# A change to a kernel

A Trainium2 kernel in Tile. Each change is traced through the code before it is run; then its result is given, and at the end why.

## The inputs

From the reference program:

~~~python
D_MODEL = 1024
BATCH = 1
SEQ = 2048
DEPTH = 1
N_MIXERS = 2
N_MEM = 256
MIX_WIDTH = D_MODEL
MEM_HEADS = 4
MEM_WIDTH = MIX_WIDTH // 4
MEM_HEAD_DIM = MEM_WIDTH // MEM_HEADS
MAIN_WIDTH = MIX_WIDTH - MEM_WIDTH
MLA_HEADS = 12
QK_NOPE = 64
QK_ROPE = 32
V_HEAD = MAIN_WIDTH // MLA_HEADS
Q_LORA = (3 * D_MODEL) // 8
KV_LORA = D_MODEL // 4
ROPE_THETA = 10000.0
Q_BLOCK = 128
FNET_GROUPS = 4
FNET_GROUP_DIM = MAIN_WIDTH // FNET_GROUPS
EPS = 1e-6
MLA_IN = Q_LORA + KV_LORA + QK_ROPE + MEM_WIDTH + MIX_WIDTH
FNET_IN = MAIN_WIDTH + MEM_WIDTH + MIX_WIDTH
kernel_name = "hybrid_mla_fnet_memory_encoder"
_drawn_inputs = setup_inputs
def setup_inputs(seed: int = 0) -> dict:
    key = jax.random.key(seed)
    ks = jax.random.split(key, 24)
    f32 = jnp.float32
    def w(k, shape, fan_in):
        return jax.random.normal(k, shape, f32) * (fan_in ** -0.5)
    def gain(k, n):
        return 1.0 + 0.02 * jax.random.normal(k, (n,), f32)
    x = jax.random.normal(ks[0], (BATCH, SEQ, D_MODEL), f32)
    mem = jax.random.normal(ks[1], (BATCH, N_MEM, D_MODEL), f32)
    offsets = jax.random.randint(ks[2], (BATCH, 1), 0, 1024, dtype=jnp.int32)
    positions = (jnp.arange(SEQ, dtype=jnp.int32)[None, :] + offsets).astype(jnp.int32)
    return {
        "x": x,
        "mem": mem,
        "positions": positions,
        "norm_g_l0": gain(ks[3], D_MODEL),
        "w_in_l0": w(ks[4], (D_MODEL, MLA_IN), D_MODEL),
        "q_norm_g_l0": gain(ks[5], Q_LORA),
        "kv_norm_g_l0": gain(ks[6], KV_LORA),
        "w_uq_l0": w(ks[7], (Q_LORA, MLA_HEADS * (QK_NOPE + QK_ROPE)), Q_LORA),
        "w_ukv_l0": w(ks[8], (KV_LORA, MLA_HEADS * (QK_NOPE + V_HEAD)), KV_LORA),
        "mem_norm_g_l0": gain(ks[9], D_MODEL),
        "w_mem_kv_l0": w(ks[10], (D_MODEL, 2 * MEM_WIDTH), D_MODEL),
        "w_out_l0": w(ks[11], (MIX_WIDTH, D_MODEL), MIX_WIDTH),
        "norm_g_l1": gain(ks[12], D_MODEL),
        "w_in_l1": w(ks[13], (D_MODEL, FNET_IN), D_MODEL),
        "w_fnet_l1": w(ks[14], (FNET_GROUPS, FNET_GROUP_DIM, FNET_GROUP_DIM), FNET_GROUP_DIM),
        "mem_norm_g_l1": gain(ks[15], D_MODEL),
        "w_mem_kv_l1": w(ks[16], (D_MODEL, 2 * MEM_WIDTH), D_MODEL),
        "w_out_l1": w(ks[17], (MIX_WIDTH, D_MODEL), MIX_WIDTH),
        "final_norm_g": gain(ks[18], D_MODEL),
    }
def setup_inputs(seed=0):
    import zlib
    import numpy as np
    out = dict(_drawn_inputs(seed))
    spreads = {}
    factors = {'norm_g_l0': 8.0,
     'q_norm_g_l0': 8.0,
     'kv_norm_g_l0': 8.0,
     'mem_norm_g_l0': 8.0,
     'final_norm_g': 2.903}
    for name, (base, spread) in spreads.items():
        noise = np.random.default_rng([zlib.crc32(name.encode()), seed]).standard_normal(out[name].shape)
        drawn = base * np.exp(spread * noise) if base else spread * noise
        out[name] = __import__('jax').numpy.asarray(drawn.astype(out[name].dtype))
    for name, factor in factors.items():
        out[name] = (out[name] * factor).astype(out[name].dtype)
    return out
~~~

## The kernel

This version passes the check below. Parts that the changes do not touch are left out, as marked.

~~~python
from contextlib import ExitStack
import concourse.bass as bass
import concourse.tile as tile
from concourse import mybir
from concourse.masks import make_identity
from concourse._compat import with_exitstack
F16 = mybir.dt.float16
F32 = mybir.dt.float32
BF16 = mybir.dt.bfloat16
I32 = mybir.dt.int32
AF = mybir.ActivationFunctionType
ALU = mybir.AluOpType
AX = mybir.AxisListType
PSUM = bass.MemoryType.PSUM
P = 128
SEQ = 2048
DM = 1024
NT = SEQ // P
NK = DM // P
NMEM = 256
HEADS = 12
NPAIR = HEADS // 2
NOPE = 64
ROPE = 32
QKD = NOPE + ROPE
VD = 64
MHEADS = 4
QL = 384
KVL = 256
QMEM = 256
NW1 = QL + KVL + ROPE + QMEM
HW1 = NW1 // 2
NPT = NT // 2
GATE = 1024
EPS = 1e-6
CH = 512
NCH = SEQ // CH
TPC = CH // P
WS = 64.0
IWS = 1.0 / WS
XS = 16.0
XW = 1.0 / (XS * WS)
BS = 1.0 / 16.0
WO_AT = [(40 + (8 + 8 * i) // 16, (8 + 8 * i) % 16, f, i) for i in range(8) for f in (0, 1)]
WO_AT += [(43 + (24 + 6 * i) // 16, (24 + 6 * i) % 16, f, i) for i in range(8) for f in (0, 2)]
LN16 = 2.772588722239781
SC_MLA = 1.0 / float(96.0 ** 0.5)
SC_MEM = 1.0 / 8.0
MROW = 64.0
INV_FREQ = [1.0, 0.5623413324356079, 0.3162277638912201, 0.17782793939113617,
# ... lines 51 to 53 left out
PI = 3.141592653589793
TWO_PI_PARTS = [6.28125, 0.0019354820251464844, -1.7484555314695172e-07]
MAGIC = 12582912.0
@with_exitstack
def kernel_body(ctx: ExitStack, tc: tile.TileContext, a, out: bass.AP):
# ... lines 59 to 63 left out
    sb = ctx.enter_context(tc.tile_pool(name="sb", bufs=1))
    ps = ctx.enter_context(tc.tile_pool(name="ps", bufs=1, space=PSUM))
    pin = [False]
    class Ordered:
        def __init__(self, eng):
            self.eng = eng
        def __getattr__(self, name):
            f = getattr(self.eng, name)
            def g(*args, **kw):
                ins = f(*args, **kw)
                if pin[0]:
                    tc.keep_in_program_order(ins)
                return ins
            return g
    vec, act, gps = Ordered(nc.vector), Ordered(nc.scalar), Ordered(nc.gpsimd)
    dram = ctx.enter_context(tc.tile_pool(name="dram", bufs=1, space=bass.MemoryType.DRAM))
    TAGS = {"B": 29, "V": 4, "W1": 9, "cn": 4, "st": 4, "sm": 2,
            "sc": 3, "m": 3, "pv": 2}
    cnt = [0]
    def T(tag, shape, dt):
        cnt[0] += 1
        return sb.tile(shape, dt, tag=tag, bufs=TAGS[tag], name=f"{tag}_{cnt[0]}")
    def PT(tag):
        cnt[0] += 1
        return ps.tile([P, 512], F32, tag=tag, bufs=TAGS[tag], name=f"ps_{tag}_{cnt[0]}")
    strict = [False]
    def mm(o, lhsT, rhs, start, stop):
        ins = nc.tensor.matmul(o, lhsT, rhs, start=start, stop=stop, skip_group_check=True)
        if strict[0]:
            tc.keep_in_program_order(ins)
        return ins
    def transpose(o, i):
        ins = nc.tensor.transpose(o, i, ident)
        if strict[0]:
            tc.keep_in_program_order(ins)
    def stt(o, i0, s, i1, op0, op1):
        vec.scalar_tensor_tensor(out=o, in0=i0, scalar=s, in1=i1, op0=op0, op1=op1)
    def tsc(o, i, s1, s2, op0, op1):
        vec.tensor_scalar(out=o, in0=i, scalar1=s1, scalar2=s2, op0=op0, op1=op1)
    def acopy(o, i, scale=1.0):
        act.activation(o, i, AF.Copy, scale=scale)
    def evac_hilo(hi, lo, p, scale=1.0):
        acopy(hi, p, scale)
        if scale == 1.0:
            vec.tensor_tensor(lo, p, hi, op=ALU.subtract)
        else:
            stt(lo, p, scale, hi, ALU.mult, ALU.subtract)
    mhalf = sb.tile([P, 2], F32, name="mhalf")
    gps.memset(mhalf, -0.5)
    warm = T("st", [P, 1], F32)
    act.activation(warm, mhalf[:, 0:1], AF.Sin)
    ident = sb.tile([P, P], F32, name="ident")
    make_identity(nc, ident)
    ident16 = sb.tile([P, P], F16, name="ident16")
    vec.tensor_copy(ident16, ident)
    ctab = sb.tile([P, NT, 16], F32, name="ctab")
    stab = sb.tile([P, NT, 16], F32, name="stab")
    cqT = sb.tile([P, 2, 3, SEQ], F16, tag="cq", bufs=1, name="cqT")
    ckvT = sb.tile([P, 2, 2, SEQ], F16, tag="ckv", bufs=1, name="ckvT")
    def load(o, i):
        tc.keep_in_program_order(nc.sync.dma_start(o, i))
    def rsqrt(v, r, t):
        gps.tensor_tensor(r, v, mhalf[:, 0:v.shape[-1]], op=ALU.pow)
        if v.shape[-1] == 1:
            stt(t, v, r, r, ALU.mult, ALU.mult)
        else:
            vec.tensor_tensor(t, r, r, op=ALU.mult)
            vec.tensor_tensor(t, t, v, op=ALU.mult)
        tsc(t, t, -0.5, 1.5, ALU.mult, ALU.add)
        vec.tensor_tensor(r, r, t, op=ALU.mult)
    def rms_rows(src, junk, n, scale=1.0):
        st = T("st", [P, 4], F32)
        act.activation(junk, src, AF.Square, scale=scale, accum_out=st[:, 0:1])
        tsc(st[:, 1:2], st[:, 0:1], 1.0 / n, EPS, ALU.mult, ALU.add)
        rsqrt(st[:, 1:2], st[:, 2:3], st[:, 3:4])
        return st[:, 2:3]
    def row_norm(xn):
        hT = T("B", [P, 2, NK, P], F16)
        r = rms_rows(xn, hT[:, 0].rearrange("p k t -> p (k t)").bitcast(BF16), DM)
        vec.tensor_scalar(out=xn, in0=xn, scalar1=r, scalar2=None, op0=ALU.mult)
        return hT
    def row_T(xn, hT, scale=1.0):
        for hf in range(2):
            pt = PT("m")
            for k in range(4):
                kk = hf * 4 + k
                transpose(pt[:, k * P:(k + 1) * P], xn[:, kk * P:(kk + 1) * P])
            p3 = pt.rearrange("p (k t) -> p k t", k=4)
            evac_hilo(hT[:, 0, hf * 4:hf * 4 + 4, :], hT[:, 1, hf * 4:hf * 4 + 4, :], p3, scale)
    def split_w(hi, lo, src, s=WS):
        acopy(hi, src, s)
        stt(lo, src, s, hi, ALU.mult, ALU.subtract)
    def rope(t1, t2, c, s, pa, pb, pc):
        gps.tensor_tensor(pa, t1, c, op=ALU.mult)
        gps.tensor_tensor(pb, t2, s, op=ALU.mult)
        gps.tensor_tensor(pc, t1, s, op=ALU.mult)
        gps.tensor_tensor(t1, pa, pb, op=ALU.subtract)
        gps.tensor_tensor(pa, t2, c, op=ALU.mult)
        gps.tensor_tensor(t2, pa, pc, op=ALU.add)
    gcol = sb.tile([P, 2 * NK], F32, name="gcol")
    nc.sync.dma_start(gcol, a["gcols"])
    junk = sb.tile([P, QL], BF16, name="junk")
    raws = {}
    W1r = {}
    def load_xT(t):
        raws[t] = T("B", [P, DM], F32)
        load(raws[t], a["xT"][t])
    def load_w1(k):
        W1r[k] = T("B", [P, NW1], F32)
        load(W1r[k], w_in[k * P:(k + 1) * P, 0:NW1])
    KORD = (0, 4, 1, 5, 2, 6, 3, 7)
    load_w1(0)
    load_xT(0)
    load_w1(4)
    load_xT(1)
    for k in KORD[2:]:
        load_w1(k)
    load_xT(2)
    load_xT(3)
    gc = T("cn", [P, QL + KVL], F32)
    load(gc[:, 0:QL], a["q_norm_g_l0"].partition_broadcast(P))
    load(gc[:, QL:QL + KVL], a["kv_norm_g_l0"].partition_broadcast(P))
    posi = T("cn", [P, 2 * NT], F32)
    load(posi[:, 0:NT].bitcast(I32), a["posT"])
    load(posi[:, NT:NT + 16], a["inv_freq"].partition_broadcast(P))
    gx = sb.tile([P, NK], F32, name="gx")
    vec.tensor_scalar(out=gx, in0=gcol[:, 0:NK], scalar1=XS, scalar2=None, op0=ALU.mult)
    vec.tensor_scalar(out=gcol, in0=gcol, scalar1=WS, scalar2=None, op0=ALU.mult)
    rt = sb.tile([P, NT, 3], F32, name="rt")
    def stats(t):
        xs = T("V", [P, DM], F32)
        load(xs, x[t * P:(t + 1) * P, :])
        r = rms_rows(xs, xs, DM)
        gps.tensor_scalar(out=rt[:, t, 0:1], in0=r, scalar1=XW, scalar2=None, op0=ALU.mult)
    def make_tables():
        w = T("cn", [P, 560], F32)
        fr = posi[:, NT:NT + 16]
        posc = w[:, 16:32]
        vec.tensor_copy(posc, posi[:, 0:NT].bitcast(I32))
        angf = w[:, 32:288]
        kf = w[:, 288:544]
        a3 = angf.rearrange("p (t f) -> p t f", t=NT)
        vec.tensor_tensor(a3, posc.unsqueeze(2).to_broadcast([P, NT, 16]),
                                fr.unsqueeze(1).to_broadcast([P, NT, 16]), op=ALU.mult)
        tsc(kf, angf, 1.0 / (2.0 * PI), MAGIC, ALU.mult, ALU.add)
        vec.tensor_scalar(out=kf, in0=kf, scalar1=-MAGIC, scalar2=None, op0=ALU.add)
        for c in TWO_PI_PARTS:
            stt(angf, kf, -c, angf, ALU.mult, ALU.add)
        tsc(angf, angf, PI, -PI, ALU.min, ALU.max)
        act.activation(stab.rearrange("p t f -> p (t f)"), angf, AF.Sin)
# ... lines 214 to 217 left out
    def hilo(dst, src, eng):
        acopy(dst[0], src)
        eng.tensor_tensor(dst[1], src, dst[0], op=ALU.subtract)
        return dst
    def gain(xr):
        x3 = xr.rearrange("p (k t) -> p k t", k=NK)
        vec.tensor_tensor(x3, x3, gx.unsqueeze(2).to_broadcast([P, NK, P]), op=ALU.mult)
    def scale(xr):
        acopy(xr, xr, XS)
    def x_steps(i, pre):
        o = ops[i] = {}
        H = DM // 2
        def sub(out, i0, i1, op=ALU.subtract):
            gps.tensor_tensor(out, i0, i1, op=op)
        def two(name, src, eng):
            w = T("W1", [P, 2, H], F16)
            o[name] = hilo((w[:, 0], w[:, 1]), src, eng)
        def first():
            x0, x1 = raws[2 * i], raws[2 * i + 1]
            pre(x0)
            pre(x1)
        hs = []
        def second():
            x0, x1 = raws.pop(2 * i), raws.pop(2 * i + 1)
            w = T("B", [P, 2, DM], F16)
            hilo((w[:, 0], w[:, 1]), x0, vec)
            o["A11"] = (w[:, 0, 0:H], w[:, 1, 0:H])
            o["A12"] = (w[:, 0, H:DM], w[:, 1, H:DM])
            hs.extend((x0[:, 0:H], x0[:, H:DM], x1[:, 0:H], x1[:, H:DM]))
            two("A22", hs[3], vec)
        def third():
            x0a, x0b, x1a, x1b = hs
            sub(x1b, x1a, x1b, ALU.add)
            sub(x1a, x1a, x0a)
            sub(x0a, x0a, x1b)
            two("S2", x0a, vec)
            sub(x0b, x0b, x0a, ALU.add)
            two("S3", x1a, gps)
            two("S1", x1b, gps)
            two("S4", x0b, gps)
        return [first, second, third]
    def prod_mm(ps_, i, an, wn, start, stop, blk, cols=None, js=range(4), fill=None):
        hi, lo = ops[i][an]
        for j in js:
# ... lines 262 to 265 left out
            if cols is None:
                o = ps_[:, 0:wh.shape[-1]]
            else:
                o, wh, wl = ps_[:, cols], wh[:, cols], wl[:, cols]
            mm(o, lo[:, js_], wh, start and j == 0, False)
# ... lines 271 to 274 left out
    def w1(name, j, hl):
        return W1b[(name, j)][:, hl, :]
    def w1_row(k):
        t = T("B", [P, 2, 2, HW1], F16)
        r2 = W1r[k].rearrange("p (b c) -> p b c", b=2)
        acopy(t[:, :, 0], r2, gcol[:, k:k + 1])
        stt(t[:, :, 1], r2, gcol[:, k:k + 1], t[:, :, 0], ALU.mult, ALU.subtract)
        for b in range(2):
            W1b[("B%d%d" % (1 + k // 4, 1 + b), k % 4)] = t[:, b]
    def w1_split(name, j, dst, src, eng):
        W1b[(name, j)] = dst
        hilo((dst[:, 0], dst[:, 1]), src, eng)
    w1h, w1t = {}, {}
    def w1_sum(n, j):
        g, gg = gcol[:, j:j + 1], gcol[:, j + 4:j + 5]
        if n == 0:
            r1, r2 = W1r[j], W1r[j + 4]
            w1h[j] = (r1[:, 0:HW1], r1[:, HW1:NW1], r2[:, 0:HW1], r2[:, HW1:NW1])
            w1t[j] = T("B", [P, 2, 2, HW1], F16)
        b11, b12, b21, b22 = w1h[j]
        if n == 0:
            gps.tensor_tensor(b11, b12, b11, op=ALU.subtract)
            acopy(b22, b22, gg)
        elif n == 1:
            stt(b12, b12, g, b22, ALU.mult, ALU.subtract)
            stt(b22, b11, g, b22, ALU.mult, ALU.subtract)
            acopy(w1t[j][:, 0, 0], b22)
        elif n == 2:
            W1b[("T2", j)] = d = w1t[j][:, 0]
            vec.tensor_tensor(d[:, 1], b22, d[:, 0], op=ALU.subtract)
        elif n == 3:
            if j % 2 == 0:
                w1t["T3"] = T("B", [P, 2, 2, HW1], F16)
            w1_split("T3", j, w1t["T3"][:, j % 2], b12, vec)
        elif n == 4:
            d = W1b[("T1", j)] = w1t[j][:, 1]
            acopy(d[:, 0], b11, g)
            stt(d[:, 1], b11, g, d[:, 0], ALU.mult, ALU.subtract)
        else:
            stt(b21, b21, gg, b22, ALU.mult, ALU.add)
            w1_split("T4", j, W1b[("B12", j)], b21, gps)
    A = {}
    def a_tile(c, j):
        if (c, j) not in A:
            A[(c, j)] = T("B", [P, TPC, 256], F32)
        return A[(c, j)]
    rows = {}
    H1 = HW1
    CR = NW1 - QMEM - HW1
    def qrow(t):
        return a_tile(t // TPC, 3)[:, t % TPC, :]
    def c11(i, X):
        acopy(rows[2 * i][:, 0:H1], X[:, 0:H1])
    def c_right(t, Z):
        r = rows[t]
        vec.tensor_tensor(r[:, H1:H1 + CR], r[:, H1:H1 + CR], Z[:, 0:CR], op=ALU.add)
        vec.tensor_tensor(qrow(t), r[:, H1 + CR:NW1], Z[:, CR:H1], op=ALU.add)
    def c21(i, Y):
        r = rows[2 * i + 1]
        vec.tensor_tensor(r[:, 0:H1], r[:, 0:H1], Y[:, 0:H1], op=ALU.add)
    def p1(i, X):
        rows[2 * i] = T("B", [P, NW1], F32)
        rows[2 * i + 1] = T("B", [P, NW1], F32)
        acopy(rows[2 * i + 1][:, 0:H1], X[:, 0:H1])
    def u_(i, t, Y):
        vec.tensor_tensor(rows[t][:, H1:NW1], Y[:, 0:H1], rows[2 * i + 1][:, 0:H1], op=ALU.add)
    krT = [None]
    def post_a(t):
        r = rows[t]
        st = T("st", [P, 8], F32)
        act.activation(junk, r[:, 0:QL], AF.Square, scale=rt[:, t, 0:1], accum_out=st[:, 0:1])
        act.activation(junk[:, 0:KVL], r[:, QL:QL + KVL], AF.Square, scale=rt[:, t, 0:1], accum_out=st[:, 1:2])
        tsc(st[:, 2:3], st[:, 0:1], 1.0 / QL, EPS, ALU.mult, ALU.add)
        tsc(st[:, 3:4], st[:, 1:2], 1.0 / KVL, EPS, ALU.mult, ALU.add)
        rsqrt(st[:, 2:4], st[:, 4:6], st[:, 6:8])
        vec.tensor_scalar(out=st[:, 4:6], in0=st[:, 4:6], scalar1=rt[:, t, 0:1], scalar2=None, op0=ALU.mult)
        stt(r[:, 0:QL], r[:, 0:QL], st[:, 4:5], gc[:, 0:QL], ALU.mult, ALU.mult)
        stt(r[:, QL:QL + KVL], r[:, QL:QL + KVL], st[:, 5:6], gc[:, QL:QL + KVL], ALU.mult, ALU.mult)
        kr = r[:, QL + KVL:QL + KVL + ROPE]
        acopy(kr, kr, rt[:, t, 0:1])
        sm = T("sm", [P, 3, 16], F32)
        rope(kr[:, 0:16], kr[:, 16:32], ctab[:, t, :], stab[:, t, :], sm[:, 0], sm[:, 1], sm[:, 2])
    def post_b(t):
        cn = rows.pop(t)
        kr = cn[:, QL + KVL:QL + KVL + ROPE]
        p1 = PT("m")
        for j in range(3):
            transpose(p1[:, j * P:(j + 1) * P], cn[:, j * P:(j + 1) * P])
        p2 = PT("m")
        for j in range(2):
            transpose(p2[:, j * P:(j + 1) * P], cn[:, QL + j * P:QL + (j + 1) * P])
        transpose(p2[0:ROPE, 2 * P:3 * P], kr)
        sl = slice(t * P, (t + 1) * P)
        evac_hilo(cqT[:, 0, :, sl], cqT[:, 1, :, sl], p1[:, 0:QL].rearrange("p (j t) -> p j t", j=3))
        evac_hilo(ckvT[:, 0, :, sl], ckvT[:, 1, :, sl], p2[:, 0:KVL].rearrange("p (j t) -> p j t", j=2))
        khi, klo = krT
        evac_hilo(khi[NOPE:QKD, sl], klo[NOPE:QKD, sl], p2[0:ROPE, 2 * P:3 * P])
# ... lines 372 to 375 left out
    def load_mem(m):
        memT[m] = T("B", [P, DM], F32)
        load(memT[m], mem[m * P:(m + 1) * P, :])
    def mem_T(m):
        xn = memT[m]
        memT[m] = row_norm(xn)
        row_T(xn, memT[m])
    def load_wmem(h, q):
        wf = T("V", [P, 4, QMEM], F32)
        src = a["w_mem_kv_l0"][q * 512:(q + 1) * 512, h * QMEM:(h + 1) * QMEM]
        load(wf, src.rearrange("(k p) c -> p k c", p=P))
        wt = T("B", [P, 4, 2, QMEM], F16)
        for i in range(4):
            kk = NK + q * 4 + i
            split_w(wt[:, i, 0], wt[:, i, 1], wf[:, i, :], gcol[:, kk:kk + 1])
        wms.setdefault(h, []).append(wt)
    def wsl(k, h, hl, lo, n):
        return wms[h][k // 4][:, k % 4, hl, lo:lo + n]
    def mem_acc(h, q):
# ... lines 395 to 402 left out
        for k in range(q * 4, q * 4 + 4):
            for m in range(2):
                mT = memT[m]
                for i in range(2):
# ... lines 407 to 411 left out
                    elif i == 0:
# ... lines 413 to 415 left out
                        st = k == 0
                    else:
                        continue
                    for n, (l, r) in enumerate(terms):
                        mm(o, l, r, st and n == 0, k == NK - 1 and n == 2)
        if q == 1:
            for i in range(2):
                if h == 0:
                    for j in range(2):
                        evac_hilo(kmem[0][0:NOPE, i, j, 0, :], kmem[0][0:NOPE, i, j, 1, :],
                                  pp[i][j * 64:(j + 1) * 64, 0:NMEM], IWS)
                else:
                    p3 = pp[i][:, 0:QMEM].rearrange("p (h d) -> p h d", h=MHEADS)
                    evac_hilo(vmem[0][:, i, :, VD:2 * VD], vmem[0][:, i, :, 0:VD], p3, IWS)
    class Group:
        pass
    def max_steps(g):
# ... lines 433 to 436 left out
        def part(qt, kb):
            def f():
                if g.mcol is None:
                    g.mcol = T("st", [P, TPC, nkb], F32)
                pm = PT("m")
                mm(pm[:, 0:w], g.qhi[0:g.kd, qt * P:(qt + 1) * P], g.khi(kb * w, w), True, True)
                vec.tensor_reduce(g.mcol[:, qt, kb:kb + 1], pm[:, 0:w], axis=AX.X, op=ALU.max)
            return f
        def fin():
            mr = T("st", [P, TPC], F32)
            if nkb > 1:
                vec.tensor_reduce(mr, g.mcol, axis=AX.X, op=ALU.max)
            else:
                vec.tensor_copy(mr, g.mcol.rearrange("p a b -> p (a b)"))
            mh = T("st", [P, TPC], F16)
            tsc(mh, mr, 1.0 / MROW, -LN16 / (g.scale * MROW), ALU.mult, ALU.add)
            pr = PT("m")
            for qt in range(TPC):
                mm(pr[g.dim:g.dim + 1, qt * P:(qt + 1) * P], mh[:, qt:qt + 1], ident16, qt == 0, qt == TPC - 1)
            acopy(g.qhi[g.dim:g.dim + 1, :], pr[g.dim:g.dim + 1, :])
# ... lines 457 to 462 left out
    def scores(g, u):
# ... lines 464 to 466 left out
        kh1 = g.khi(u * P, P, g.dim + 1 - g.kd)
        mm(s, kl, g.qhi[0:g.kd, :], True, False)
        mm(s, kh, g.qlo[0:g.kd, :], False, False)
        mm(s, kh1, g.qhi[0:g.dim + 1, :], False, True)
        phl, pf = g.alloc()
        if pf is None:
            pf = s
        cast = g.last and u % 2 == 0
        if not cast:
            act.activation(phl[:, 0, :], s, AF.Exp, scale=g.scale)
        act.activation(pf, s, AF.Exp, scale=g.scale)
        if cast:
            vec.tensor_copy(phl[:, 0, :], pf)
        eng = gps if (g.pool_every and ucount[0] % g.pool_every == 0) else vec
        ucount[0] += 1
        eng.tensor_tensor(phl[:, 1, :], pf, phl[:, 0, :], op=ALU.subtract)
        g.p[u] = phl
    def pv(g, u):
        if u == 0:
            g.pv = [PT(g.pvtag), PT(g.pvtag)]
        phl = g.p.pop(u)
        last = u == g.nkeys // P - 1
        vl, vh = g.v(u)
        W = 2 * VD + 1
        for qt in range(TPC):
            o = g.pv[qt // 2]
            b = (qt % 2) * W
            mm(o[:, b:b + W], phl[:, 0, qt * P:(qt + 1) * P], vl, u == 0 and qt % 2 == 0, False)
            mm(o[:, b + VD:b + W], phl[:, 1, qt * P:(qt + 1) * P], vh, False, last)
    def norm_pair(o3):
        sm = T("sm", [P, 2, VD], F32)
        rc = T("st", [P, 2, 1], F32)
        acopy(sm, o3[:, :, 0:VD])
        vec.reciprocal(rc, o3[:, :, 2 * VD:2 * VD + 1])
        vec.tensor_tensor(sm, o3[:, :, VD:2 * VD], sm, op=ALU.add)
        return [(j, sm[:, j, :], rc[:, j, :]) for j in range(2)]
    def evac(g):
        W = 2 * VD + 1
        for i in range(2):
            o3 = g.pv[i][:, 0:2 * W].rearrange("p (q w) -> p q w", q=2)
            at = a_tile(g.c, g.col // 256)
            for j, sm, r in norm_pair(o3):
                vec.tensor_scalar(out=at[:, i * 2 + j, g.col % 256:g.col % 256 + VD], in0=sm, scalar1=r,
                                        scalar2=None, op0=ALU.mult)
    LAG = 3
    class Stream:
        def __init__(self):
            self.pending = []
        def unit(self, g, u):
            scores(g, u)
            self.pending.append((g, u))
            if len(self.pending) > LAG:
                self.pop()
        def pop(self):
            g, u = self.pending.pop(0)
            pv(g, u)
            if u == g.nkeys // P - 1:
                evac(g)
        def flush(self):
            while self.pending:
                self.pop()
# ... lines 528 to 530 left out
    def mem_steps(t):
        st = {}
        W = 2 * VD + 1
        def qm():
            q = st["q"] = T("W1", [NOPE + 1, MHEADS, 2, P], F16)
            qn = T("cn", [P, QMEM], F32)
            acopy(qn, qrow(t), rt[:, t, 0:1])
            pt = PT("m")
            for i in range(2):
                transpose(pt[:, i * P:(i + 1) * P], qn[:, i * P:(i + 1) * P])
            for j in range(2):
                evac_hilo(q[0:NOPE, j::2, 0, :], q[0:NOPE, j::2, 1, :],
                          pt[j * 64:(j + 1) * 64, 0:2 * P].rearrange("p (i t) -> p i t", i=2))
        def kt(h, hl, o, n, e=0):
            return kmem[0][0:NOPE + e, h // 2, h % 2, hl, o:o + n]
        def mx():
            mc = T("st", [P, MHEADS], F32)
            for i in range(2):
                pm = PT("m")
                for j in range(2):
                    h = 2 * i + j
                    mm(pm[:, j * NMEM:(j + 1) * NMEM], st["q"][0:NOPE, h, 0, :], kt(h, 0, 0, NMEM), j == 0, True)
                vec.tensor_reduce(mc[:, 2 * i:2 * i + 2], pm.rearrange("p (j k) -> p j k", j=2),
                                        axis=AX.X, op=ALU.max)
            mh = T("st", [P, MHEADS], F16)
            tsc(mh, mc, 1.0 / MROW, -LN16 / (SC_MEM * MROW), ALU.mult, ALU.add)
            st["mh"] = mh
        def fin():
            pr = PT("m")
            for h in range(MHEADS):
                mm(pr[NOPE:NOPE + 1, h * P:(h + 1) * P], st["mh"][:, h:h + 1], ident16, h == 0, h == MHEADS - 1)
            acopy(st["q"][NOPE:NOPE + 1, :, 0, :], pr[NOPE:NOPE + 1, :].rearrange("p (h t) -> p h t", h=MHEADS))
        def sc():
# ... lines 564 to 566 left out
            for u in range(2):
                s = PT(mtag[0])
                for h in range(MHEADS):
                    o = s[:, h * P:(h + 1) * P]
                    mm(o, kt(h, 1, u * P, P), q[0:NOPE, h, 0, :], h == 0, False)
                    mm(o, kt(h, 0, u * P, P), q[0:NOPE, h, 1, :], False, False)
                    mm(o, kt(h, 0, u * P, P, 1), q[:, h, 0, :], False, True)
                ph = mtile[0][:, u]
                act.activation(ph[:, 0, :], s, AF.Exp, scale=SC_MEM)
                act.activation(s, s, AF.Exp, scale=SC_MEM)
                vec.tensor_tensor(ph[:, 1, :], s, ph[:, 0, :], op=ALU.subtract)
        def pvs():
# ... lines 579 to 595 left out
    def mla_alloc():
        if not upool:
            upool.extend(T("B", [P, 1024], F32) for _ in range(4))
        tl = upool[uidx[0] % 4]
        uidx[0] += 1
        return tl[:, 0:512].bitcast(F16).rearrange("p (a b) -> p a b", a=2), tl[:, 512:1024]
# ... lines 602 to 606 left out
    def load_wp(p):
        su = T("cn", [P, 3, 2 * QKD], F32)
        nc.sync.dma_start(su, a["wuq"][p].rearrange("(k p) c -> p k c", p=P))
        sk = T("cn", [P, 2, 2 * P], F32)
        nc.sync.dma_start(sk, a["wukv"][p].rearrange("(k p) c -> p k c", p=P))
        Ws[p] = (su, sk)
    def prep_w(p):
        if p not in Ws:
            load_wp(p)
        su, sk = Ws.pop(p)
        wu = T("W1", [P, 2, 3, 2 * QKD], F16)
        split_w(wu[:, 0], wu[:, 1], su)
        wk = T("W1", [P, 2, 2, 2 * P], F16)
        split_w(wk[:, 0], wk[:, 1], sk)
        Wp[p] = (wu, wk)
    def alloc_k(p):
        Kt[p] = [[T("B", [P, SEQ], F16) for _ in range(2)] if p or hd else list(krT) for hd in range(2)]
        for hd in range(2):
            gps.memset(Kt[p][hd][0][QKD:QKD + 1, :], -MROW)
        if p:
            copy_kr(p)
    def copy_kr(p):
        for hd in range(2):
            for new, old in zip(Kt[p][hd], krT):
                if new is not old:
                    nc.sync.dma_start(new[NOPE:QKD, :], old[NOPE:QKD, :])
        krT[:] = Kt[p][0]
    def alloc_v(p):
        Vt[p] = [T("V", [P, NT, 2 * VD + 1], F16) for _ in range(2)]
        for hd in range(2):
            gps.memset(Vt[p][hd][:, :, 2 * VD:2 * VD + 1], 1.0 / BS)
    def prep_k(p, c):
        wk = Wp[p][1]
        pk = PT("m")
        sl = slice(c * CH, (c + 1) * CH)
        for k in range(2):
            whi = wk[:, 0, k, 0:P]
            wlo = wk[:, 1, k, 0:P]
            mm(pk, wlo, ckvT[:, 0, k, sl], k == 0, False)
            mm(pk, whi, ckvT[:, 1, k, sl], False, False)
            mm(pk, whi, ckvT[:, 0, k, sl], False, k == 1)
        for hd in range(2):
            hi, lo = Kt[p][hd]
            evac_hilo(hi[0:NOPE, sl], lo[0:NOPE, sl], pk[hd * 64:(hd + 1) * 64, :], IWS)
# ... lines 651 to 667 left out
    def prep_q_steps(p, c):
        hold = {}
        sl = slice(c * CH, (c + 1) * CH)
        NP = 2 * NOPE
        RP = 2 * ROPE
        def rope_nat():
            wu = Wp[p][0]
            pq = PT("m")
            for i in range(TPC):
                ts_ = slice((c * TPC + i) * P, (c * TPC + i + 1) * P)
                o = pq[:, i * RP:(i + 1) * RP]
                for k in range(3):
                    mm(o, cqT[:, 1, k, ts_], wu[:, 0, k, NP:], k == 0 and i == 0, False)
                    mm(o, cqT[:, 0, k, ts_], wu[:, 1, k, NP:], False, False)
                    mm(o, cqT[:, 0, k, ts_], wu[:, 0, k, NP:], False, k == 2)
            W = TPC * RP
            qn = T("cn", [P, W + 3 * P], F32)
            acopy(qn[:, 0:W], pq[:, 0:W], IWS)
            q4 = qn[:, 0:W].rearrange("p (t h d) -> p t h d", t=TPC, h=2)
            pa, pb, pc = [qn[:, W + n * P:W + (n + 1) * P].rearrange("p (t h f) -> p t h f", t=TPC, h=2)
                          for n in range(3)]
            t0 = c * TPC
            cs = ctab[:, t0:t0 + TPC, :].unsqueeze(2).to_broadcast([P, TPC, 2, 16])
            sn = stab[:, t0:t0 + TPC, :].unsqueeze(2).to_broadcast([P, TPC, 2, 16])
            rope(q4[:, :, :, 0:16], q4[:, :, :, 16:32], cs, sn, pa, pb, pc)
            hold["q"] = qn
        def nope():
            wu = Wp[p][0]
            pq = PT("m")
            for k in range(3):
                mm(pq, wu[:, 1, k, 0:NP], cqT[:, 0, k, sl], k == 0, False)
                mm(pq, wu[:, 0, k, 0:NP], cqT[:, 1, k, sl], False, False)
                mm(pq, wu[:, 0, k, 0:NP], cqT[:, 0, k, sl], False, k == 2)
            for hd in range(2):
                qt = T("W1", [QKD + 1, 2, CH], F16)
                evac_hilo(qt[0:NOPE, 0, :], qt[0:NOPE, 1, :], pq[hd * NOPE:(hd + 1) * NOPE, :], IWS)
                Qt[(p, hd, c)] = qt
        def tr():
            pq = PT("m")
            for i in range(TPC):
                transpose(pq[0:RP, i * P:(i + 1) * P], hold["q"][:, i * RP:(i + 1) * RP])
            for hd in range(2):
                qt = Qt[(p, hd, c)]
                evac_hilo(qt[NOPE:QKD, 0, :], qt[NOPE:QKD, 1, :], pq[hd * ROPE:(hd + 1) * ROPE, :])
        return [rope_nat, nope, tr]
    def mla_group(p, hd, c):
        g = Group()
        g.kd = QKD
        g.c, g.col = c, (p * 2 + hd) * VD
        g.nkeys, g.dim, g.scale = SEQ, QKD, SC_MLA
        hi, lo = Kt[p][hd]
        g.khi = lambda o, n, e=0: hi[0:QKD + e, o:o + n]
# ... lines 720 to 723 left out
        g.p = {}
        g.pool_every = 1 if (p, hd, c) == (0, 0, 0) else 3
        g.last = (p, hd, c) == (NPAIR - 1, 1, NCH - 1)
        g.pvtag, g.sctag = "pv", "sc"
# ... lines 728 to 732 left out
    def fill():
        point[0] += 1
        if hq and (hq[0][0] <= point[0] or not fq):
            hq.pop(0)[1]()
        elif fq:
            f = fq.pop(0)
            if f is not None:
                f()
    def first_pair():
        C = [[PT("pv"), PT("pv")], [PT("m"), PT("m")]]
        hl = []
        def x_hl(t):
            xr = raws.pop(t)
            w = T("B", [P, 2, DM], F16)
            acopy(w[:, 0], xr, XS)
            stt(w[:, 1], xr, XS, w[:, 0], ALU.mult, ALU.subtract)
            hl.append(w)
        def part(k, t):
            for n in range(2):
                o = C[t][n][:, 0:HW1]
                name, j = "B%d%d" % (1 + k // 4, 1 + n), k % 4
                wh, wl = w1(name, j, 0), w1(name, j, 1)
                xs = slice(k * P, (k + 1) * P)
                mm(o, hl[t][:, 0, xs], wh, k == KORD[0], False)
                mm(o, hl[t][:, 1, xs], wh, False, False)
                mm(o, hl[t][:, 0, xs], wl, False, k == KORD[-1])
        xs = x_steps(1, scale)
        w1_row(KORD[0])
        x_hl(0)
        part(KORD[0], 0)
        w1_row(KORD[1])
        part(KORD[1], 0)
        x_hl(1)
        part(KORD[0], 1)
        part(KORD[1], 1)
        def row(k):
            w1_row(k)
            for t in range(2):
                part(k, t)
        row(1)
        row(5)
        row(2)
        w1_sum(0, 0)
        row(6)
        w1_sum(1, 0)
        w1_sum(0, 1)
        xs[0]()
        row(3)
        w1_sum(2, 0)
        w1_sum(1, 1)
        row(7)
        w1_sum(0, 2)
        xs[1]()
        w1_sum(2, 1)
        w1_sum(1, 2)
        w1_sum(0, 3)
        xs[2]()
        w1_sum(2, 2)
        w1_sum(1, 3)
        w1_sum(2, 3)
        def evac():
            for t in range(2):
                rows[t] = T("B", [P, NW1], F32)
                acopy(rows[t][:, 0:H1], C[t][0][:, 0:H1])
                acopy(rows[t][:, H1:H1 + CR], C[t][1][:, 0:CR])
                acopy(qrow(t), C[t][1][:, CR:H1])
        return evac
    def pair(i, hooks={}):
        X, Y, Z = PT("sc"), PT("sc"), PT("sc")
        t0, t1 = 2 * i, 2 * i + 1
        for n, (ps_, an, wn, st, sp, after) in enumerate((
                (X, "A11", "B11", True, False, lambda: p1(i, X)),
                (Y, "S2", "T2", True, False, lambda: u_(i, t0, Y)),
                (X, "A12", "B21", False, True, lambda: c11(i, X)),
                (Y, "S3", "T3", False, False, lambda: u_(i, t1, Y)),
                (Z, "S1", "T1", True, False, lambda: c_right(t1, Z)),
                (Y, "A22", "T4", False, True, lambda: c21(i, Y)),
                (Z, "S4", "B22", False, True, lambda: c_right(t0, Z)))):
            prod_mm(ps_, i, an, wn, st, sp, w1, fill=fill)
            after()
            for f in hooks.get(n, ()):
                f()
    first = {}
    def first_max():
        first["g"] = mla_group(0, 0, 0)
        fq.extend(max_steps(first["g"]))
    pin[0] = True
    evac0 = first_pair()
    sums = lambda n: [lambda j=j: w1_sum(n, j) for j in range(4)]
    pair(1, {0: [evac0] + sums(3), 1: sums(4) + [lambda: stats(0), lambda: stats(1)], 2: sums(5),
             3: [make_tables, lambda: (load_xT(4), load_xT(5))]})
    pin[0] = False
    stats(2)
    stats(3)
    for s in x_steps(2, scale):
        s()
    load_xT(6)
    load_xT(7)
    def mem_prep():
        for m in range(2):
            fq.extend([lambda m=m: load_mem(m), None, None, lambda m=m: mem_T(m)])
        for h in range(2):
            for q in range(2):
                fq.extend([lambda h=h, q=q: load_wmem(h, q), None, lambda h=h, q=q: mem_acc(h, q)])
    mwave = []
    for t in range(NT):
        mwave.extend([(5 * t + 3 * n, t, n) for n in range(5)])
    mwave.sort()
    mst = {}
    def mem_upto(t):
        while mwave and mwave[0][1] <= t:
            _, u, n = mwave.pop(0)
            fq.append(lambda u=u, n=n: mst.setdefault(u, mem_steps(u) if u not in mst else None)[n]())
    for i in range(NPT):
        strict[0] = i > 1
        if i > 1:
            pair(i)
        strict[0] = False
        for t in (2 * i + 1, 2 * i):
            if t + 4 < NT:
                stats(t + 4)
            post_a(t)
            hq.append((point[0] + (9 if t % 2 else 13), lambda t=t: post_b(t)))
        if 1 < i < NPT - 1:
            for s in x_steps(i + 1, scale):
                s()
            if i + 2 < NPT:
                load_xT(2 * i + 4)
                load_xT(2 * i + 5)
        if i == 0:
            mem_prep()
        if i > 0:
            mem_upto(2 * i - 1)
    strict[0] = True
    load_wp(0)
    mem_upto(NT - 1)
    rest = [lambda: (prep_w(0), alloc_k(0))] + [lambda c=c: prep_k(0, c) for c in range(2)] + prep_q_steps(0, 0)
    rest += [lambda: copy_kr(0), lambda: prep_k(0, 2), lambda: prep_k(0, 3), lambda: alloc_v(0)]
    rest += [lambda c=c: prep_v(0, c) for c in range(NCH)]
    rest += [first_max]
    for n, f in enumerate(rest):
        fq.insert(min(2 + 2 * n, len(fq)), f)
    while hq or fq:
        fill()
    mems = []
    mtag[0] = "m"
    strict[0] = False
    order = [(p, hd, c) for p in range(NPAIR) for c in range(NCH) for hd in range(2)]
    cur = first["g"]
    wot = []
    wob = {}
    wo_in = w_in[:, NW1:NW1 + GATE]
    raw = {}
    def load_wo(i):
        j, n = i // 2, i % 2
        r = []
        for b in range(2):
            t = T("cn", [P, 2, 256], F32)
            rows = wo_in[(j + 4 * b) * P:(j + 4 * b + 1) * P, :].rearrange("p (b c) -> p b c", b=2)
            nc.sync.dma_start(t, rows[:, :, n * 256:(n + 1) * 256])
            r.append(t)
        raw[i] = r
    def wo_hilo(hi, lo, src, eng):
        if eng is nc.scalar:
            tc.keep_in_program_order(act.activation(hi, src, AF.Copy, scale=WS))
            acopy(src, src, WS)
            gps.tensor_tensor(lo, src, hi, op=ALU.subtract)
            return
        else:
            tc.keep_in_program_order(eng.tensor_scalar(out=hi, in0=src, scalar1=WS, scalar2=None, op0=ALU.mult))
        stt(lo, src, WS, hi, ALU.mult, ALU.subtract)
    def wo_diff(i):
        j, n = i // 2, i % 2
        r1, r2 = raw.pop(i)
        if not wot:
            wot.extend(T("B", [P, 2, 2, 512], F16) for _ in range(4))
            wob["t"] = sb.tile([P, 4, 2, 2, 512], F16, tag="ckv", bufs=1, name="wob_t")
# ... lines 910 to 917 left out
    def wo_base(i):
        j, n = i // 2, i % 2
        r1, r2 = raw.pop(i)
        if "b" not in wob:
            wob["b"] = sb.tile([P, 4, 2, 3, 512], F16, tag="cq", bufs=1, name="wob_b")
        w = wob["b"]
        nsl = slice(n * 256, (n + 1) * 256)
        wo_hilo(w[:, j, 0, 0, nsl], w[:, j, 1, 0, nsl], r1[:, 0], gps)
        wo_hilo(w[:, j, 0, 1:3, nsl], w[:, j, 1, 1:3, nsl], r2, gps)
    def wo(name, k, hl):
        if name in ("T1", "T3"):
            return wot[k][:, hl, ("T1", "T3").index(name), :]
        if name in ("T4", "T2"):
            return wob["t"][:, k, hl, ("T4", "T2").index(name), :]
        return wob["b"][:, k, hl, ("B11", "B21", "B22").index(name), :]
    for gi, (p, hd, c) in enumerate(order):
        slots = [[] for _ in range(16)]
        j = gi % 8
        if hd == 0:
            np_, nc_ = (p, c + 1) if c < NCH - 1 else (p + 1, 0)
            if p == NPAIR - 1 and c:
                np_, nc_ = p, c + 2
# ... lines 940 to 959 left out
        if gi == len(order) - 1:
            slots[3].append(lambda: (load_xT(0), load_xT(1)))
            for u, s in zip((7, 9, 11), x_steps(0, gain)):
                slots[u].append(s)
        if gi + 1 < len(order):
            hold = {}
            def mk(n, key):
                def f():
                    if "g" not in hold:
                        hold["g"] = mla_group(*key)
                        hold["s"] = max_steps(hold["g"])
                    hold["s"][n]()
                return f
            for n in range(16):
                slots[(n * 13) // 16 if True else n].append(mk(n, order[gi + 1]))
            slots[14].append(mk(16, order[gi + 1]))
        for u in range(16):
# ... lines 977 to 984 left out
    scr = {n: dram.tile([P, 4, 2, w, 512], F16, name="scr_" + n) for n, w in (("t", 2), ("b", 3))}
    vo_in = a["w_out_l0"]
    def vo_load(i):
        j, n = i // 2, i % 2
        r = T("B", [P, 4, 256], F32)
        for b in range(2):
            src = vo_in[(j + 4 * b) * P:(j + 4 * b + 1) * P, :].rearrange("p (b c) -> p b c", b=2)
            nc.sync.dma_start(r[:, 2 * b:2 * b + 2], src[:, :, n * 256:(n + 1) * 256])
        return r
    def vo_hilo(hi, lo, src):
        acopy(hi, src, WS)
        stt(lo, src, WS, hi, ALU.mult, ALU.subtract)
# ... lines 997 to 1012 left out
    def vo_base(i):
        j, n = i // 2, i % 2
        nsl = slice(n * 256, (n + 1) * 256)
        r = vo_load(i)
        s = T("B", [P, 2, 3, 256], F16)
        vo_hilo(s[:, 0, 0], s[:, 1, 0], r[:, 0])
        vo_hilo(s[:, 0, 1:3], s[:, 1, 1:3], r[:, 2:4])
        for hl in range(2):
            nc.sync.dma_start(scr["b"][:, j, hl, :, nsl], s[:, hl])
    def vo_base_load():
        vb["b"] = [T("B", [P, 2, 2, 512], F16) for _ in range(4)]
        vb["c"] = [T("B", [P, 2, 2, 512], F16) for _ in range(2)]
        for j in range(4):
            nc.sync.dma_start(vb["b"][j], scr["b"][:, j, :, 0:2, :])
            nc.sync.dma_start(vb["c"][j // 2][:, j % 2], scr["b"][:, j, :, 2, :])
    def vo_diff_load():
        vb["t"] = sb.tile([P, 4, 2, 2, 512], F16, tag="ckv", bufs=1, name="vob_t")
        for j in range(4):
            nc.sync.dma_start(vb["t"][:, j], scr["t"][:, j])
    def vo(name, k, hl):
        if name in ("T1", "T3"):
            return wv[k][:, hl, ("T1", "T3").index(name), :]
        if name in ("T4", "T2"):
            return vb["t"][:, k, hl, ("T4", "T2").index(name), :]
        if name == "B22":
            return vb["c"][k // 2][:, k % 2, hl, :]
        return vb["b"][k][:, hl, ("B11", "B21").index(name), :]
    def silu(src, t, h):
        tmp = T("B", [P, 2, 512], F32)
        th, e = tmp[:, 0], tmp[:, 1]
        act.activation(th, src, AF.Tanh, scale=rt[:, t, 1:2])
        act.activation(e, src, AF.Relu, scale=rt[:, t, 2:3])
        act.activation(th, th, AF.Abs)
        act.activation(e, e, AF.Exp, scale=-1.0)
        stt(e, src, rt[:, t, 1:2], e, ALU.mult, ALU.mult)
        stt(e, th, 1.0, e, ALU.add, ALU.mult)
        for q in range(2):
            at = A[(t // TPC, 2 * h + q)][:, t % TPC, :]
            gps.tensor_tensor(at, at, e[:, q * 256:(q + 1) * 256], op=ALU.mult)
    def add(o, i0, i1):
        vec.tensor_tensor(o, i0, i1, op=ALU.add)
    def gate_pair(i):
        t0, t1 = 2 * i, 2 * i + 1
        X, Y, Z = PT("sc"), PT("sc"), PT("sc")
        run = lambda ps_, an, wn, st, sp: prod_mm(ps_, i, an, wn, st, sp, wo, fill=fill)
        q1, u2, u3 = [T("cn", [P, 512], F32) for _ in range(3)]
        run(X, "A11", "B11", True, False)
        acopy(q1, X)
        run(Z, "S1", "T1", True, False)
        run(Y, "S2", "T2", True, False)
        add(u2, Y, q1)
        run(Y, "S3", "T3", False, False)
        add(u3, Y, q1)
        add(u3, u3, Z)
        silu(u3, t1, 1)
        run(Y, "A22", "T4", False, True)
        add(q1, q1, Y)
        silu(q1, t1, 0)
        run(X, "A12", "B21", False, True)
        silu(X, t0, 0)
        run(Z, "S4", "B22", False, True)
        add(u2, u2, Z)
        silu(u2, t0, 1)
    for i, c in ((1, 0.5), (2, -1.0)):
        vec.tensor_scalar(out=rt[:, :, i:i + 1], in0=rt[:, :, 0:1], scalar1=c, scalar2=None, op0=ALU.mult)
    held = {}
    def branch_T(i):
        o = {}
        g1, g2 = 2 * i, 2 * i + 1
        def tr(t, h):
            pt = PT("m")
            for k in range(4):
                at = A[(t // TPC, 2 * h + k // 2)][:, t % TPC, (k % 2) * P:(k % 2 + 1) * P]
                transpose(pt[:, k * P:(k + 1) * P], at)
            return pt
        def put(name, p, dst, eng):
            o[name] = hilo((dst[:, 0:4 * P], dst[:, 4 * P:8 * P]), p, eng)
        def comb(x0, x1, op, out=None):
            t = out if out is not None else T("cn", [P, 512], F32)
            vec.tensor_tensor(t, x0, x1, op=op)
            return t
# ... lines 1094 to 1108 left out
        def rest():
            a12 = tr(g1, 1)
            put("A12", a12, half[:, 1], vec)
            s4 = comb(a12, s2, ALU.subtract)
            put("S4", s4, T("W1", [P, 8 * P], F16), gps)
        return rest
    strict[0] = True
    for i in range(NPT):
        if i + 1 < NPT:
            load_xT(2 * i + 2)
            load_xT(2 * i + 3)
        for n in range(3):
            k = 3 * i + n
            if k < 8:
                fq.append(lambda k=k: vo_diff(k))
            elif k < 16:
                fq.append(lambda k=k: vo_base(k - 8))
        if i == NPT - 1:
            vo_base_load()
        if i + 1 < NPT:
            for s in x_steps(i + 1, gain):
                s()
        if i == NPT - 1:
            fq.extend([None] * 16)
            fq.append(lambda: vo_diff_load())
# ... lines 1134 to 1136 left out
    SC = IWS / BS
    chain = [None]
    def prod(ps_, i, an, wn, start, stop, cols=None):
        args = (ps_, i, an, wn, start, stop, vo, cols)
        if chain[0] is None or start:
            chain[0] = prod_mm(*args)
        else:
            with tc.issue_after(chain[0].ins):
                chain[0] = prod_mm(*args)
    yt = sb.tile([P, 5, DM], F32, tag="cq", bufs=1, name="yt")
    gf = yt[:, 4]
    nc.scalar.dma_start(gf, a["final_norm_g"].partition_broadcast(P))
    L, R = slice(0, 512), slice(512, DM)
    def finish(t, y, junk):
        r = rms_rows(y, junk, DM)
        stt(y, y, r, gf, ALU.mult, ALU.mult)
        nc.sync.dma_start(outf[t * P:(t + 1) * P, :], y)
    for i in range(NT // 2):
        strict[0] = i > 0
        t0, t1 = 2 * i, 2 * i + 1
        last = i == NT // 2 - 1
        y0, y1 = yt[:, (i % 2) * 2], yt[:, (i % 2) * 2 + 1]
        nc.sync.dma_start(y0, x[t0 * P:(t0 + 1) * P, :])
# ... lines 1160 to 1162 left out
        X, Y, Z = PT("pv" if i else "sc"), PT("sc"), PT("sc")
        prod(X, i, "A11", "B11", True, False)
        acopy(p1, X, SC)
        gps.tensor_tensor(y1[:, L], y1[:, L], p1, op=ALU.add)
        prod(Y, i, "S2", "T2", True, False)
        stt(u2, Y, SC, p1, ALU.mult, ALU.add)
        gps.tensor_tensor(y0[:, R], y0[:, R], u2, op=ALU.add)
        prod(X, i, "A12", "B21", False, True)
        stt(y0[:, L], X, SC, y0[:, L], ALU.mult, ALU.add)
        prod(Y, i, "S3", "T3", False, False)
        stt(u3, Y, SC, p1, ALU.mult, ALU.add)
        gps.tensor_tensor(y1[:, R], y1[:, R], u3, op=ALU.add)
        if not last:
            rest = branch_T(i + 1)
        prod(Z, i, "S1", "T1", True, last)
        stt(y1[:, R], Z, SC, y1[:, R], ALU.mult, ALU.add)
        if last:
# ... lines 1180 to 1192 left out
    def square(y, junk, cs, n):
        act.activation(junk[:, cs], y[:, cs], AF.Square, accum_out=sq[:, n:n + 1])
    def rstd(n0, n1):
        st = T("st", [P, 4], F32)
        vec.tensor_reduce(st[:, 0:1], sq[:, n0:n1], axis=AX.X, op=ALU.add)
        tsc(st[:, 1:2], st[:, 0:1], 1.0 / DM, EPS, ALU.mult, ALU.add)
        rsqrt(st[:, 1:2], st[:, 2:3], st[:, 3:4])
        return st[:, 2:3]
# ... lines 1201 to 1208 left out
    for n in range(2):
        cs = slice(n * 256, (n + 1) * 256)
        ys = slice(512 + n * 256, 512 + (n + 1) * 256)
        Z = PT("pv" if n else "sc")
# ... lines 1213 to 1217 left out
    vec.tensor_scalar(out=yg[:, L], in0=yg[:, L], scalar1=r0, scalar2=None, op0=ALU.mult)
# ... lines 1219 to 1221 left out
_INS = ["x", "mem", "w_in_l0", "q_norm_g_l0", "kv_norm_g_l0", "w_mem_kv_l0", "w_out_l0", "final_norm_g"]
def kernel(**inputs):
# ... lines 1224 to 1229 left out
    def put(name, a):
        a = _np.ascontiguousarray(a)
        arrays[f"in_{name}_dram"] = a
        aps[name] = nc.dram_tensor(f"in_{name}_dram", a.shape, mybir.dt.from_np(a.dtype),
                                   kind="ExternalInput").ap()
# ... lines 1235 to 1247 left out
    out = nc.dram_tensor("out_0_dram", (1, SEQ, DM), F32, kind="ExternalOutput").ap()
# ... lines 1249 to 1253 left out
~~~

## The check

Each version is built for the chip and then run in the instruction-level simulator with its race detector on. The run must end, and the outputs must be finite and agree with the reference within bounds. A version can fail by a data race, a semaphore race, a deadlock, NaN or inf, wrong values, a read of memory that it has not written, or a refusal by the build. The simulator fills memory that was never written with NaN and refuses most reads of bytes that still belong to an earlier tile. Tile gives a tile its slot at its first write; tiles of one tag take their slots in the order in which the code first writes them, while other ready work may be reordered; a deadlock over slots is found when the kernel is built. The race detector takes semaphore waits and drains, with what follows from them, as order. Queue order serves between TensorE's matmuls and transposes, except in the row-tile case below; on another engine it does not order a compute instruction's write after an earlier compute instruction's read, whatever the distance. It also counts as data races, when nothing orders them, two engines on one PSUM bank and 32-partition quadrant, reads included; two matmuls from different row tiles of one tiling mode into one bank and quadrant; and two Pool instructions in which different Q7 cores both read or both write the same 16 partitions, the cores being counted from each operand's start partition. A wait on an engine's compute instruction covers its earlier compute instructions. Most reads of SBUF or PSUM bytes last written under another tensor's name are refused, padding included.

## Change 1, to the kernel above

~~~diff
--- before.py
+++ after.py
@@ -176,10 +176,12 @@
     load_xT(0)
     load_w1(4)
     load_xT(1)
-    for k in KORD[2:]:
+    for k in KORD[2:6]:
         load_w1(k)
     load_xT(2)
     load_xT(3)
+    for k in KORD[6:]:
+        load_w1(k)
     gc = T("cn", [P, QL + KVL], F32)
     load(gc[:, 0:QL], a["q_norm_g_l0"].partition_broadcast(P))
     load(gc[:, QL:QL + KVL], a["kv_norm_g_l0"].partition_broadcast(P))
@@ -305,7 +307,7 @@
         elif n == 3:
             if j % 2 == 0:
                 w1t["T3"] = T("B", [P, 2, 2, HW1], F16)
-            w1_split("T3", j, w1t["T3"][:, j % 2], b12, vec)
+            w1_split("T3", j, w1t["T3"][:, j % 2], b12, vec if j % 2 else gps)
         elif n == 4:
             d = W1b[("T1", j)] = w1t[j][:, 1]
             acopy(d[:, 0], b11, g)
@@ -774,19 +776,19 @@
         row(2)
         w1_sum(0, 0)
         row(6)
+        xs[0]()
         w1_sum(1, 0)
         w1_sum(0, 1)
-        xs[0]()
+        xs[1]()
         row(3)
         w1_sum(2, 0)
+        row(7)
         w1_sum(1, 1)
-        row(7)
         w1_sum(0, 2)
-        xs[1]()
+        xs[2]()
         w1_sum(2, 1)
         w1_sum(1, 2)
         w1_sum(0, 3)
-        xs[2]()
         w1_sum(2, 2)
         w1_sum(1, 3)
         w1_sum(2, 3)
@@ -819,15 +821,14 @@
     pin[0] = True
     evac0 = first_pair()
     sums = lambda n: [lambda j=j: w1_sum(n, j) for j in range(4)]
-    pair(1, {0: [evac0] + sums(3), 1: sums(4) + [lambda: stats(0), lambda: stats(1)], 2: sums(5),
-             3: [make_tables, lambda: (load_xT(4), load_xT(5))]})
-    pin[0] = False
-    stats(2)
-    stats(3)
-    for s in x_steps(2, scale):
-        s()
-    load_xT(6)
-    load_xT(7)
+    def unpin():
+        pin[0] = False
+    load_xT(4)
+    load_xT(5)
+    xs = x_steps(2, scale)
+    pair(1, {0: [evac0] + sums(3), 1: sums(4), 2: sums(5) + [unpin, lambda: stats(0), lambda: stats(1)],
+             3: [make_tables, xs[0], xs[1]], 4: [lambda: stats(2), lambda: stats(3)], 5: [xs[2]],
+             6: [lambda: (load_xT(6), load_xT(7)), lambda: stats(4), lambda: stats(5)]})
     def mem_prep():
         for m in range(2):
             fq.extend([lambda m=m: load_mem(m), None, None, lambda m=m: mem_T(m)])
@@ -846,24 +847,20 @@
     for i in range(NPT):
         strict[0] = i > 1
         if i > 1:
-            pair(i)
-        strict[0] = False
+            hooks = {}
+            if i + 1 < NPT:
+                xs = x_steps(i + 1, scale)
+                hooks = {1: [xs[0]], 2: [xs[1]], 3: [xs[2]], 5: [lambda t=t: stats(t) for t in (2 * i + 2, 2 * i + 3)]}
+            if i + 2 < NPT:
+                hooks[4] = [lambda: (load_xT(2 * i + 4), load_xT(2 * i + 5))]
+            pair(i, hooks)
         for t in (2 * i + 1, 2 * i):
-            if t + 4 < NT:
-                stats(t + 4)
             post_a(t)
             hq.append((point[0] + (9 if t % 2 else 13), lambda t=t: post_b(t)))
-        if 1 < i < NPT - 1:
-            for s in x_steps(i + 1, scale):
-                s()
-            if i + 2 < NPT:
-                load_xT(2 * i + 4)
-                load_xT(2 * i + 5)
         if i == 0:
             mem_prep()
         if i > 0:
             mem_upto(2 * i - 1)
-    strict[0] = True
     load_wp(0)
     mem_upto(NT - 1)
     rest = [lambda: (prep_w(0), alloc_k(0))] + [lambda c=c: prep_k(0, c) for c in range(2)] + prep_q_steps(0, 0)
~~~

### Trace

1. The hunks in diff order.
 - Load order: `load_w1` for k=3 and k=7 moves behind `load_xT(2)`, `load_xT(3)`. Tag B, sync queue.
 - `w1_sum` n==3: the low half of T3 goes to gps for even j.
 - `first_pair`: `xs[0..2]` and `row(7)` move earlier among the `w1_sum` calls. Tags B and W1.
 - `pair(1)`: xT(4), xT(5) load before the pair. `unpin`, stats 0 to 5, `make_tables`, `x_steps(2)` and the loads of xT(6), xT(7) become hooks. Tags B, W1, V, st, cn.
 - Pairs i>1: `x_steps(i+1)`, its stats and the loads of 2i+4, 2i+5 become hooks inside the pair. `strict[0]` is no longer dropped after the pair, and the later `strict[0] = True` is gone.

2. Load order. KORD is (0,4,1,5,2,6,3,7), so `KORD[2:6]` is 1,5,2,6 and `KORD[6:]` is 3,7. Eight W1r tiles and raws 0 to 3 are still loaded, 12 B slots of 29. `row(3)` and `row(7)` are the only early readers of the last two, and the RAW waits come from Tile. Closed.

3. T3 on Pool. `eng.tensor_tensor(dst[1], src, dst[0], op=ALU.subtract)` has SBUF operands only: b12 fp32, the new tile f16. All start at partition 0 with 128 rows, so each Q7 core stays on its own 16 partitions; the Trainium skill's GPSIMD page assigns core k partitions 16k to 16k+15. `dst[0]` comes from `acopy`, a cross-engine dependency that Tile guards with a semaphore. Closed.

4. `first_pair` data order. Does any `w1_sum` spoil a raw row before `w1_row` reads it? `w1_sum(0, j)` writes b12 of W1r[j] and b22 of W1r[j+4]. Sum (0,0) follows rows 0 and 4; (0,1) follows rows 1 and 5; (0,2) follows rows 2 and 6; (0,3) follows row(7). `w1_sum(1,1)` follows (0,1). The three x steps keep their order, and raws 2 and 3 are loaded. Values are unchanged.

5. B slots up to `pair(1)`. Rows 0 and 4 and the two `x_hl` tiles free raws 0 and 1. At the end of `first_pair` the live tiles are 8 W1r, 8 row tiles, 4 w1t (first written by n==1) and the `A11`/`A12` tile of x_steps(1): 21. The `hl` pair goes after the parts of k=7, and raws 2 and 3 after `xs[2]`. The new loads of xT(4), xT(5) make 23.

6. B slots inside `pair(1)`, in first-write order. `p1` writes rows[3]: 24. `evac0` writes rows[0], a_tile(0,3), rows[1]: 27. `sums(3)` writes two T3 tiles: 29. Then `u_(i, t0, Y)` first writes rows[2]: a thirtieth tile. Does that hang? Without the two loads the count is 28. The first halves W1r[0..3] go only after `sums(4)`, whose `stt` is pinned on the Vector engine behind `u_`, so they cannot help. Raws 4 and 5 go at hook 5, later still.

7. Correction to the picture in step 6: one more tile can leave. The A11/A12 tile has as its last reader the n=2 product `(X, "A12", "B21", False, True, ...)`. Those matmuls need X after p1's `acopy`, the row tiles of k=4 to 7, and the A12 halves; none needs rows[2] or Y. For pair 1 `strict[0]` is False, and `pin` wraps only vec, act and gps, so the matmuls are not pinned behind `u_`. The fill queues are empty in pair 1, so no filled work sits between. TensorE can run n=2 while `u_` waits, the A11 slot is released, and rows[2] takes it: 29 of 29. The remaining condition is that another engine's ready work is not stopped by `u_`, which Tile's scheduling allows.

8. After that, `sums(4)` frees 4 and `sums(5)` frees 4 more, leaving 21. `xs[1]` at hook 3 adds the next A11 tile, 22. `xs[2]` frees raws 4 and 5, and hook 6 loads 6 and 7. No pressure.

9. W1 in pair 1, 9 slots. Five tiles of x_steps(1) are live. A22' is written at hook 3, when S2 and S3 are finished; S2', S3', S1', S4' at hook 5, when only S4 is still to be read. At most 6 are live. Fits.

10. W1 in a middle pair. Hook 2 writes A22', hook 3 the other four. After n=3 the old S1, A22 and S4 remain: 3+5 = 8, plus the q tiles of `mem_steps`. `mem_upto(2i-1)` stops before the next tile's step 0; for i=1 the popped sequence ends at t0 step 3, leaving only q of t=1 live once drained. That is 9 of 9. If two q were live, would S4' hang? It would wait for S1, read in n=4, or for an older q's step 3. TensorE would be blocked only by a later tile's `mx` needing a q queued behind S4', and in `mwave` that comes four entries after the freeing step 3. How often `prod_mm` fills lies in left-out lines, so the margin is not certain.

11. B in pair 2. Start: 14 weight tiles, A11, raws 6 and 7, rows 0 to 3, a_tile 0: 22. mem tiles, rows 4 and 5 and the krT pair add up towards 28 before A11' at hook 2, while each `post_b` frees a row. A wait there would be met by the n=2 product or a `post_b`, neither of which needs A11'. Loads 8 and 9 follow the release of raws 6 and 7. Some allocations (kmem, vmem) are left out, but no cycle shows.

12. Coverage. Stats: 0 to 5 in pair 1, 2i+2 and 2i+3 for i=2 to 6, so 6 to 15; each comes before its `post_a`, which reads `rt[:, t, 0:1]`. Loads: 6 and 7 in pair 1, then 8 to 15 for i=2 to 5. Pair 6 runs x_steps(7), pair 7 has no hooks. The hooks run inside the same trip, so late binding of `i` does no harm. All 16 rows of rt and raws are written.

13. `strict`. Between pairs `post_a` issues no matmul or transpose. After the loop i=7 leaves `strict[0]` True, as the removed line did. `unpin` runs as the fifth item of hook 2, so `make_tables` and the x steps are free, with data order by Tile. The V tile and st tile of `stats` are consumed inside the call. Closed.

14. Weighing. Nothing touches values, PSUM banks or operand legality. The riskiest new access is the first write of rows[2] in `u_` with 30 tiles wanted from 29; it is closed by the unpinned n=2 product that releases the A11/A12 tile. The W1 count of 9 in 9 comes next. Forecast: the version passes, with a slot deadlock as the main alternative.

Verdict before the run: it passes the check (chance of passing: 70 in 100).

### Result

The version passed the check.

## Why change 1 passed

A near version read memory that it had not written, or went out of bounds:

~~~text
RuntimeError: Attempt to read data for sbuf tensor rt_114 (id: 31) accessed memory that's uninitialized
~~~

From that version to this one:

~~~diff
--- before.py
+++ after.py
@@ -829,5 +829,5 @@
     pair(1, {0: [evac0] + sums(3), 1: sums(4), 2: sums(5) + [unpin, lambda: stats(0), lambda: stats(1)],
              3: [make_tables, xs[0], xs[1]], 4: [lambda: stats(2), lambda: stats(3)], 5: [xs[2]],
-             6: [lambda: (load_xT(6), load_xT(7))]})
+             6: [lambda: (load_xT(6), load_xT(7)), lambda: stats(4), lambda: stats(5)]})
     def mem_prep():
         for m in range(2):
~~~

The easiest place to break was the row coverage of `rt`. The kernel before the change ran `stats(t + 4)` in the pair loop, so trips i=0 to 5 filled rows 4 to 15, rows 4 and 5 among them at i=0. Now the loop's `stats` calls are hooks of `pair(i, hooks)`, which start at i=2 with `(2 * i + 2, 2 * i + 3)`, that is rows 6 and 7. Pair 1 gives rows 0 to 3 in hooks 2 and 4. Only `lambda: stats(4), lambda: stats(5)` in hook 6 writes rows 4 and 5, before `post_a(5)` and `post_a(4)` at i=2 read `rt[:, t, 0:1]` as a scale.

The near version lacks just those two calls. Its message names `rt_114` and uninitialized memory, which fits; the instruction is not named, so the Square activation in `post_a(5)`, the first such call, is the likely reader. The deciding rule comes from the check and the message: most reads of never-written bytes are refused, this one among them. The other rows hold: i=2 to 6 give 6 to 15.

On a chip. No chip run of this version is shown, and a pass in the simulator leaves that open.

The trace in hindsight. The forecast was right. Step 12 decided it: its list of rows 0 to 5, then 6 to 15, holds when recounted, though step 14 named a slot wait in tag B as the main risk. Step 4 is false in "writes b12 of W1r[j]": in `gps.tensor_tensor(b11, b12, b11, op=ALU.subtract)` the output is b11. The tile is the same and its row split comes earlier, so the conclusion stands. Step 1 is loose in "become hooks": `stats(0)`, `stats(1)` and `make_tables` were hooks of pair 1 already, and only the two `stats` calls change hook, from 1 to 2. Step 5 credits rows 0 and 4 with freeing raws 0 and 1, but `w1_row` does not read the raws; `x_hl` alone is their last reader, and the count is unaffected. The count of 30 tiles for 29 slots recounts correctly; that of 9 W1 slots holds with only one q live. The pass settles that neither wait deadlocks in this build. Step 7 leaned on Tile's reordering and step 10 on the left-out fill in `prod_mm`; step 11 left some allocations open.

To carry over. When per-row statistics move out of a loop into hooks that start at a later trip, list the rows each trip writes and check that the first trips' rows are still written before their first reader.
